# A change to a kernel

A Trainium2 kernel in Tile. Each change is traced through the code before it is run; then its result is given, and at the end why.

## The inputs

From the reference program:

~~~python
D_MODEL = 2048
BATCH = 1
SEQ = 256
DEPTH = 1
CHUNK = 64
GLA_HEADS = 4
GLA_DK = D_MODEL // 2 // GLA_HEADS
GLA_DV = D_MODEL // GLA_HEADS
GLA_RANK = 16
GLA_TAU = 16.0
GMLP_BLOCK = 128
GMLP_GROUPS = 4
GMLP_DG = D_MODEL // GMLP_GROUPS
D_FF = ((8 * D_MODEL + 3 * 256 - 1) // (3 * 256)) * 256
PLE_DIM = 256
ALPHA = (2 * DEPTH) ** 0.25
BETA = (8 * DEPTH) ** -0.25
LN_EPS = 1e-5
SPLIT_SIZES = (
    GLA_HEADS * GLA_DK,
    GLA_HEADS * GLA_DK,
    GLA_HEADS * GLA_DV,
    GLA_HEADS * GLA_DV,
    GLA_HEADS * GLA_RANK,
    D_MODEL,
    D_MODEL,
    D_MODEL,
    D_MODEL,
)
D_IN = sum(SPLIT_SIZES)
kernel_name = "hybrid_gla_gmlp_deepnorm_block"
_first_inputs = setup_inputs
_narrow_inputs = setup_inputs
~~~

The reference program's inputs, by name, type and shape:

~~~text
x: float32 [1, 256, 2048]
p: float32 [1, 1, 256, 256]
ln0_g: float32 [2048]
ln0_b: float32 [2048]
w_in: float32 [1, 2048, 14400]
b_in: float32 [1, 14400]
w_f2: float32 [1, 4, 16, 256]
b_f2: float32 [1, 4, 256]
gla_norm_g: float32 [1, 4, 512]
gmlp_ln_g: float32 [1, 4, 512]
gmlp_ln_b: float32 [1, 4, 512]
w_s: float32 [1, 4, 128, 128]
b_s: float32 [1, 4, 128]
w_o: float32 [1, 2048, 2048]
ln1_g: float32 [1, 2048]
ln1_b: float32 [1, 2048]
w_gu: float32 [1, 2048, 11264]
w_down: float32 [1, 5632, 2048]
w_pg: float32 [1, 2048, 2048]
b_pg: float32 [1, 2048]
w_pu: float32 [1, 256, 2048]
ln2_g: float32 [1, 2048]
ln2_b: float32 [1, 2048]
~~~

## The kernel

This version passes the check below. Parts that the changes do not touch are left out, as marked.

~~~python
from collections import deque
from contextlib import ExitStack
import concourse.bass as bass
import concourse.tile as tile
from concourse import mybir
from concourse.masks import make_identity
from concourse._compat import with_exitstack
F32 = mybir.dt.float32
F32R = mybir.dt.float32r
AF = mybir.ActivationFunctionType
ALU = mybir.AluOpType
P = 128
D = 2048
S = 256
NT = S // P
KT = D // P
CH = 64
NCH = S // CH
H = 4
DK = 256
DV = 512
R = 16
DFF = 5632
# ... lines 24 to 33 stand in the diff
TAU = 16.0
C_Q, C_K, C_V, C_OG, C_FG, C_U, C_Z, C_GA, C_GB = (
    0, 1024, 2048, 4096, 6144, 6208, 8256, 10304, 12352)
@with_exitstack
def block_kernel(ctx: ExitStack, tc: tile.TileContext, x, p, ln0_g, ln0_b, w_in, b_in, w_f2, b_f2,
                 gla_norm_g, gmlp_ln_g, gmlp_ln_b, w_s, b_s, w_o, ln1_g, ln1_b, w_gu, w_down,
                 w_pg, b_pg, w_pu, ln2_g, ln2_b, out):
# ... lines 41 to 43 left out
    p, w_in, b_in, w_f2, b_f2 = p[0, 0], w_in[0], b_in[0], w_f2[0], b_f2[0]
    gla_g = gla_norm_g[0].rearrange("h v -> (h v)")
    gm_g = gmlp_ln_g[0].rearrange("h v -> (h v)")
    gm_b = gmlp_ln_b[0].rearrange("h v -> (h v)")
    w_s, b_s, w_o, w_gu, w_down = w_s[0], b_s[0], w_o[0], w_gu[0], w_down[0]
    w_pg, b_pg, w_pu = w_pg[0], b_pg[0], w_pu[0]
    ln1_g, ln1_b, ln2_g, ln2_b = ln1_g[0], ln1_b[0], ln2_g[0], ln2_b[0]
    const = ctx.enter_context(tc.tile_pool(name="const", bufs=1))
    big = ctx.enter_context(tc.tile_pool(name="big", bufs=NSLOT))
    tmp = ctx.enter_context(tc.tile_pool(name="tmp", bufs=4))
    sm = ctx.enter_context(tc.tile_pool(name="sm", bufs=4))
    pacc = ctx.enter_context(tc.tile_pool(name="pacc", bufs=5, space=bass.MemoryType.PSUM))
    paux = ctx.enter_context(tc.tile_pool(name="paux", bufs=3, space=bass.MemoryType.PSUM))
    def slot(name, dt=F32):
        return big.tile([P, 2048], dt, tag="big", name=name)
    def t2(name):
        return tmp.tile([P, CB], F32, tag="t2", name=name, bufs=NT2)
    def tr(name):
        return tmp.tile([P, CB], F32R, tag="t2", name=name, bufs=NT2)
# ... lines 63 to 66 left out
    class Feat:
        def __init__(self, name, per=8, lo_apart=True):
            self.name, self.per, self.tiles = name, per, {}
        def _tile(self, i):
            if i not in self.tiles:
                if self.per == 8:
                    self.tiles[i] = (slot(f"{self.name}h{i}", F32R), slot(f"{self.name}l{i}", F32R))
                else:
                    b = slot(f"{self.name}{i}", F32R)
                    self.tiles[i] = (b[:, :1024], b[:, 1024:])
            return self.tiles[i]
        def at(self, k, a=0, b=S, n=1):
            o = (k % self.per) * S
            return tuple(x[:, o + a:o + b] for x in self._tile(k // self.per))
        def group(self, k, n):
            o = (k % self.per) * S
            return tuple(x[:, o:o + n * S].rearrange("p (k s) -> p k s", s=S)
                         for x in self._tile(k // self.per))
    rows_t = {}
# ... lines 86 to 92 stand in the diff
    xs = [slot(f"xs{t}") for t in range(NT)]
    for t in range(NT):
        for c in range(D // XC):
            nc.sync.dma_start(xs[t][:, c * XC:(c + 1) * XC],
                              x[t * P:(t + 1) * P, c * XC:(c + 1) * XC])
    ident = const.tile([P, P], F32, name="ident")
    make_identity(nc, ident)
    mhalf = const.tile([P, 4], F32, name="mhalf")
    nc.vector.memset(mhalf, -0.5)
# ... lines 102 to 105 left out
    def load_rows(name, parts):
# ... lines 107 to 110 left out
        for key, src in parts:
            n = src.shape[0] // P
            eng = nc.scalar if name == "rows1" else nc.sync
            eng.dma_start(rows[r0:r0 + n, :], src.rearrange("(t q) -> t q", q=P))
            ROW[key] = (name, r0)
# ... lines 116 to 118 left out
    ROWS2 = [("bqk", b_in[0:2048]), ("bf2", b_f2.rearrange("h d -> (h d)")), ("ln1g", ln1_g),
             ("ln1b", ln1_b), ("bs", b_s.rearrange("g i -> (g i)")), ("bfg", b_in[C_FG:C_FG + P])]
    rows1 = load_rows("rows1", ROWS1)
    def col(key, i, n=P):
        name, r0 = ROW[key]
        return cols[name][:n, r0 + i:r0 + i + 1]
    steps = []
    halves = []
    G = {}
    jobs = deque()
    state = {"load": 0, "split": 0, "use": 0, "raw": 0, "hl": 0}
    limit = {"raw": 3, "hl": 4}
    pair_open = {}
    pending = []
    def flush():
        while pending:
            pending.pop()()
# ... lines 136 to 140 left out
    class Raw:
        def __init__(self):
            self.tile, self.left, self.name = None, 0, f"raw{len(halves)}"
    def add_half(raw, q, src, nk, ncol):
        halves.append((raw, q, src, nk, ncol))
        return len(halves)
    def add_step(split, use, need, free_raw=(), free_hl=None, hl=1):
        steps.append({"split": split, "use": use, "need": need, "free_raw": free_raw, "hl": hl,
                      "free_hl": 0, "out": None})
        i = len(steps) - 1
        if hl and free_hl is None:
            steps[i]["free_hl"] += 1
        return i
    def add_chunk(src, nk, ncol, consume, free_hl=None):
        if pair_open:
            raw, q = pair_open.pop("x"), 1
        else:
            raw, q = Raw(), 0
            pair_open["x"] = raw
        need = add_half(raw, q, src, nk, ncol)
        n = nk * ncol
        def split():
            return cut(raw.tile[:, q * 1024:q * 1024 + n], f"w{need}", n)
        return add_step(split, lambda w: consume(w[:, :n], w[:, 1024:1024 + n]), need,
                        (raw,) if q else (), free_hl)
    def cut(src, name, n=1024):
        w = slot(f"{name}_s", F32R)
        hi, lo = w[:, :n], w[:, 1024:1024 + n]
        if len(src.shape) == 3:
            hi, lo = (x.rearrange("p (a c) -> p a c", a=src.shape[1]) for x in (hi, lo))
        nc.scalar.activation(hi, src, AF.Copy)
        nc.vector.tensor_tensor(out=lo, in0=src, in1=hi.bitcast(F32), op=ALU.subtract)
        return w
    def load_one():
        raw, q, src, nk, ncol = halves[state["load"]]
        if raw.tile is None:
            raw.tile = slot(raw.name)
            state["raw"] += 1
        nc.sync.dma_start(raw.tile[:, q * 1024:q * 1024 + nk * ncol].rearrange(
# ... lines 180 to 184 left out
    def split_one():
        st = steps[state["split"]]
# ... lines 187 to 189 left out
        state["hl"] += st["hl"]
        state["raw"] -= len(st["free_raw"])
        state["split"] += 1
    def split_ready():
        return state["split"] < len(steps) and (
            state["hl"] + steps[state["split"]]["hl"] <= limit["hl"])
    def ahead(nload, nsplit):
        while state["load"] < min(nload, len(halves)):
            load_one()
        while state["split"] < min(nsplit, len(steps)):
            split_one()
    pre = {}
    def before(c, fn):
        pre.setdefault(c, []).append(fn)
    def later(n, fn):
        before(state["use"] + n, fn)
    def consume(c):
        assert c == state["use"] and c < state["split"], (c, state)
        st = steps[c]
        st["use"](st["out"])
        state["hl"] -= st["free_hl"]
        state["use"] = c + 1
    def pump(upto=None):
        end = len(steps) if upto is None else upto
        while state["use"] < end:
# ... lines 215 to 217 left out
            while True:
                if state["split"] <= c or split_ready():
                    if state["split"] < len(steps):
# ... lines 221 to 223 left out
                        continue
# ... lines 225 to 229 left out
    def wcols(w, c0, n=CB):
        return w[:, c0:c0 + n].rearrange("(kt p) c -> p kt c", p=P)
    def mm3(ps, xh, xl, wh, wl, start, stop, **kw):
        nc.tensor.matmul(ps, lhsT=xh, rhs=wh, start=start, stop=False, **kw)
        nc.tensor.matmul(ps, lhsT=xl, rhs=wh, start=False, stop=False, **kw)
        nc.tensor.matmul(ps, lhsT=xh, rhs=wl, start=False, stop=stop, **kw)
    def token_block(src, nk, xT, evac, name, held=None, halves=False):
        flush()
# ... lines 238 to 240 left out
        def one(i, n, t, c0=0, c1=CB, ps=None):
            hi, lo = st["w"][i]
            ps = st["ps"][t] if ps is None else ps
# ... lines 244 to 251 left out
        def mk(i):
            def consume(hi, lo):
                if i == 0:
                    st["ps"] = [acc(f"{name}_{t}") for t in range(NT)]
# ... lines 256 to 259 left out
                if final:
                    if keep:
                        evac(0, st["ps"][0])
                    else:
                        jobs.append(lambda: evac(0, st["ps"][0]))
                if not keep:
                    one(i, size(i), 1)
                elif i == h1_ - 1 and halves:
                    for j in range(2):
# ... lines 269 to 275 stand in the diff
                if final and not halves:
                    jobs.append(lambda: evac(1, st["ps"][1]))
            return consume
        for i in range(nchunk):
            keep = h0_ <= i < h1_
            n = add_chunk(src[:, i * KC:i * KC + size(i), :], size(i), CB, mk(i),
                          keep if keep else None)
            if keep and i == h1_ - 1:
                steps[n]["free_hl"] += h1_ - h0_
    def sums(xT, s, name):
        full = slot(f"{name}_full")
        per = xT.per
        for k in range(0, 2 * s, per):
            n = min(per, 2 * s - k)
            h, l = xT.group(k, n)
            nc.vector.tensor_tensor(out=full[:, k * S:(k + n) * S].rearrange("p (k s) -> p k s", s=S),
                                    in0=h.bitcast(F32), in1=l.bitcast(F32), op=ALU.add)
        v = full[:, :2 * s * S].rearrange("p (k o t m) -> p k o t m", o=2, t=2, m=P)
        a11, a12, a21, a22 = v[:, :, 0, 0], v[:, :, 1, 0], v[:, :, 0, 1], v[:, :, 1, 1]
        n = 4 * s * P
        f = slot(f"{name}_f")
        q = f[:, :n].rearrange("p (i k m) -> p i k m", i=4, m=P)
        nc.vector.scalar_tensor_tensor(out=q[:, 0], in0=a21, scalar=-1.0, in1=a22, op0=ALU.mult,
                                       op1=ALU.subtract)
        nc.vector.scalar_tensor_tensor(out=q[:, 1], in0=q[:, 0], scalar=-1.0, in1=a11, op0=ALU.mult,
                                       op1=ALU.subtract)
        nc.vector.tensor_tensor(out=q[:, 2], in0=a11, in1=a21, op=ALU.subtract)
        nc.vector.tensor_tensor(out=q[:, 3], in0=a12, in1=q[:, 1], op=ALU.subtract)
        if 2 * n <= 2048:
            w = slot(f"{name}_s", F32R)
            hi, lo = w[:, :n], w[:, 1024:1024 + n]
        else:
            hi, lo = slot(f"{name}_sh", F32R)[:, :n], slot(f"{name}_sl", F32R)[:, :n]
        nc.scalar.activation(hi, f[:, :n], AF.Copy)
        nc.vector.tensor_tensor(out=lo, in0=f[:, :n], in1=hi.bitcast(F32), op=ALU.subtract)
        return tuple(x.rearrange("p (i k m) -> p i k m", i=4, m=P) for x in (hi, lo))
    def pair_block(srcs, nk, xT, evacs, name, s, sT):
        npair = nk // 2
        st, B, wb = {}, {}, {}
        left = {"C11": npair, "C21": npair, "C12": npair, "C22": npair - s}
# ... lines 316 to 319 left out
        def mul(key, x, w):
            first = key not in B
            if first:
                B[key] = acc(f"{name}_{key}")
            ps = B[key]
            for j, ((xh, xl), (wh, wl)) in enumerate(zip(x, w)):
                for n, (a, b) in enumerate(((xh, wh), (xl, wh), (xh, wl))):
                    nc.tensor.matmul(ps, lhsT=a, rhs=b, start=first and j == 0 and n == 0,
                                     stop=n == 2, skip_group_check=True)
        def seed(key):
            B[key] = acc(f"{name}_{key}")
            with tc.high_priority(offset=SOON):
                nc.scalar.activation(B[key], B["C12"], AF.Copy)
        def keep(key, nm):
            st[nm] = t2(f"{name}_{nm}")
            with tc.high_priority(offset=SOON):
                nc.scalar.activation(st[nm], B[key], AF.Copy)
# ... lines 337 to 343 left out
        def done(key):
            left[key] -= 1
            if left[key] == 0:
                t, c = int(key[1]) - 1, int(key[2]) - 1
                jobs.append(lambda: evacs[c](t, B[key], st.get({"C21": "v", "C22": "p7"}.get(key))))
        def q(i, j, n=1):
            return raws[i].tile[:, j * CB:(j + n) * CB]
        def sa(i):
            add_half(raws[i], 0, srcs[0][:, 2 * i:2 * i + 2, :], 2, CB)
            need_of[i] = add_half(raws[i], 1, srcs[1][:, 2 * i:2 * i + 2, :], 2, CB)
# ... lines 354 to 392 left out
        def sd(i):
# ... lines 394 to 428 left out
        else:
            todo = [flush] + [f for x in zip(c0, c1) for f in x]
# ... lines 431 to 433 left out
    def soon(n, fn):
        before(len(steps) + n, fn)
    def pairs(w, c0, xT, evac, name, s, sT, bs=(0, 2), vecs=()):
        for b in bs:
            for key, src, o in vecs:
                soon(8, lambda key=key, src=src, o=o, b=b: rowvec(key, src, o, b))
            pair_block((wcols(w, c0 + b * CB), wcols(w, c0 + (b + 1) * CB)), KT, xT,
                       (evac(b), evac(b + 1)), f"{name}{b}", s, sT)
    def rstd_of(var, n, name, eps_scale=None):
        v = sm.tile([P, 4], F32, tag="rs", name=f"{name}_v", bufs=6)
        if eps_scale is None:
            nc.vector.tensor_scalar(out=v[:, :n], in0=var, scalar1=EPS, scalar2=None, op0=ALU.add)
        else:
            nc.vector.tensor_scalar(out=v[:, :n], in0=var, scalar1=eps_scale, scalar2=EPS,
                                    op0=ALU.mult, op1=ALU.add)
        r = sm.tile([P, 4], F32, tag="rs", name=f"{name}_r", bufs=6)
        nc.gpsimd.tensor_tensor(out=r[:, :n], in0=v[:, :n], in1=mhalf[:, :n], op=ALU.pow)
        return r
    def ln_stats_part(stats, j, src):
        nc.vector.bn_stats(out=stats[:, j, :], in_=src)
    def ln_finish(stats, n, name):
        mv = sm.tile([P, 2], F32, tag="mv", name=f"{name}_mv", bufs=6)
        nc.vector.bn_aggr(out=mv, in_=stats[:, :n, :])
        return mv, rstd_of(mv[:, 1:2], 1, name)
    def stats_tile(name):
        return sm.tile([P, 4, 6], F32, tag="st", name=name, bufs=6)
    def transpose4(src, name):
        ps = aux(name)
        for i in range(4):
            nc.tensor.transpose(ps[:, i * P:(i + 1) * P], src[:, i * P:(i + 1) * P], ident)
        return ps
    def split_to(src, xT, k0, t, eng=nc.vector):
        oh, ol = (x[:, :, t * P:(t + 1) * P] for x in xT.group(k0, 4))
        pv = src.rearrange("p (k s) -> p k s", s=P)
        nc.scalar.activation(oh, pv, AF.Copy)
        eng.tensor_tensor(out=ol, in0=pv, in1=oh.bitcast(F32), op=ALU.subtract)
    def affine(eng, out, in_, key, k):
        if eng is nc.scalar:
            nc.scalar.activation(out, in_, AF.Identity, bias=col(key + "b", k), scale=col(key + "g", k))
        else:
            eng.tensor_scalar(out=out, in0=in_, scalar1=col(key + "g", k),
                              scalar2=col(key + "b", k), op0=ALU.mult, op1=ALU.add)
    def turn_gain(ps, key, c, name, eng):
        a = t2(name)
        for i in range(4):
            sl = slice(i * P, (i + 1) * P)
            affine(eng, a[:, sl], ps[:, sl], key, c * 4 + i)
        return a
    def ln_turn(src, xT, t, c, key, name):
        ps = transpose4(src[t][:, c * CB:(c + 1) * CB], f"{name}_ps{t}_{c}")
        a = turn_gain(ps, key, c, f"{name}_{t}_{c}", nc.scalar if c == 3 else nc.vector)
        split_to(a, xT, c * 4, t)
    def pair_ps(src, k0, name):
        ps = aux(f"{name}_ps{k0}")
        for i in range(2):
            for t in range(NT):
                nc.tensor.transpose(ps[:, i * S + t * P:i * S + (t + 1) * P],
                                    src[t][:, (k0 + i) * P:(k0 + i + 1) * P], ident)
        return ps
    def pair_gain(ps, k0, key, name, eng):
        a = t2(f"{name}_{k0}")
        for i in range(2):
            sl = slice(i * S, (i + 1) * S)
            affine(eng, a[:, sl], ps[:, sl], key, k0 + i)
        return a
    def pair_split(a, xT, k0):
        xh, xl = xT.at(k0, 0, 2 * S)
        nc.scalar.activation(xh, a, AF.Copy)
        nc.vector.tensor_tensor(out=xl, in0=a, in1=xh.bitcast(F32), op=ALU.subtract)
    def ln_norm(src, dst, st, name):
        mv, r = ln_finish(st, 4, name)
        nc.vector.tensor_scalar(out=dst, in0=src, scalar1=mv[:, 0:1], scalar2=r[:, 0:1],
                                op0=ALU.subtract, op1=ALU.mult)
    def residual(g, b, c, name):
        gt, bt = rowvec(f"{name}g", g, 0, c), rowvec(f"{name}b", b, 0, c)
        for t in range(NT):
            y = h0[t][:, c * CB:(c + 1) * CB]
            nc.gpsimd.tensor_tensor(out=y, in0=y, in1=gt, op=ALU.mult)
            nc.gpsimd.tensor_tensor(out=y, in0=y, in1=bt, op=ALU.add)
    h0 = xs
    h0T = Feat("h0T")
    st0 = [stats_tile(f"st0_{t}") for t in range(NT)]
    def turn_rows(name, rows):
        ps = aux(f"{name}_ps")
# ... lines 518 to 520 left out
        ps = aux(name)
# ... lines 522 to 524 left out
    def wf_job():
        wf = G["wf"] = slot("wf")[:64, :H * DK]
# ... lines 527 to 529 left out
    def ws_job():
        ws = t2("ws")
        nc.sync.dma_start(ws.rearrange("p (g j) -> p g j", g=4), w_s.rearrange("g i j -> i g j"))
        ps = aux("wsT_ps")
        for g in range(4):
            nc.tensor.transpose(ps[:, g * P:(g + 1) * P], ws[:, g * P:(g + 1) * P], ident)
        wt = t2("wsT")
        nc.scalar.activation(wt, ps, AF.Copy)
# ... lines 538 to 555 stand in the diff
    before(14, lambda: turn_rows("rows2", G["rows2"]))
    before(14, wf_job)
    before(26, ws_job)
    def start():
        mv, r, nb = [None] * NT, [None] * NT, [None] * NT
        def stats(t, c0, c1):
            for c in range(c0, c1):
                ln_stats_part(st0[t], c, xs[t][:, c * CB:(c + 1) * CB])
        def norm_dve(t):
            nb[t] = sm.tile([P, 1], F32, tag="nb", name=f"ln0_nb{t}")
            nc.vector.scalar_tensor_tensor(out=nb[t], in0=mv[t][:, 0:1], scalar=-1.0,
                                           in1=r[t][:, 0:1], op0=ALU.mult, op1=ALU.mult)
            nc.vector.tensor_scalar(out=h0[t][:, :1024], in0=h0[t][:, :1024], scalar1=mv[t][:, 0:1],
                                    scalar2=r[t][:, 0:1], op0=ALU.subtract, op1=ALU.mult)
        def norm_act(t):
            for c in (2, 3):
                sl = slice(c * CB, (c + 1) * CB)
                nc.scalar.activation(h0[t][:, sl], h0[t][:, sl], AF.Identity, bias=nb[t],
                                     scale=r[t][:, 0:1])
        def quad(t, c=0):
            return transpose4(h0[t][:, c * CB:(c + 1) * CB], f"h0t_ps{t}_{c}")
# ... lines 577 to 596 left out
        split_to(a0, h0T, 0, 0, nc.gpsimd)
        q1 = quad(1)
        ps = pair_ps(h0, 4, "h0t")
# ... lines 600 to 602 left out
        split_to(a1, h0T, 0, 1, nc.gpsimd)
        pair_split(a, h0T, 4)
        consume(0)
        for c in range(1, 8):
            k0 = 2 * c + 4
            if k0 < KT:
# ... lines 609 to 612 left out
            if k0 < KT:
                a = pair_gain(ps, k0, "ln0", "h0t", nc.vector if c % 2 else nc.scalar)
                ahead(c + 4, c + 2)
                pair_split(a, h0T, k0)
# ... lines 617 to 621 left out
    def fg_consume(i):
        def consume(hi, lo):
# ... lines 624 to 626 left out
            for k in range(8):
                kk = i * 8 + k
                mm3(ps, hi[:, k * P:(k + 1) * P], lo[:, k * P:(k + 1) * P],
                    *h0T.at(kk), kk == 0, kk == KT - 1)
# ... lines 631 to 634 left out
    for i in range(2):
        add_chunk(wcols(w_in, C_FG, P)[:, i * 8:(i + 1) * 8, :], 8, P, fg_consume(i))
    def decay_logits():
        G["qk"] = [slot("qT"), slot("kT")]
        G["dec"] = [slot("dmn"), slot("dlg")]
        mn, lg = G["dec"]
        for i in range(4):
# ... lines 642 to 646 left out
            for j in range(2):
                tl = 2 * i + j
                pj = ps[:, j * S:(j + 1) * S]
                nc.scalar.activation(lg[:, tl * S:(tl + 1) * S], pj, AF.Abs,
                                     bias=col("bf2", tl))
                nc.vector.tensor_scalar(out=mn[:, tl * S:(tl + 1) * S], in0=pj,
                                        scalar1=col("bf2", tl), scalar2=0.0,
                                        op0=ALU.add, op1=ALU.min)
    def decay_log(i):
        lg = G["dec"][1]
        sl = slice((i % 2) * 1024, (i % 2 + 1) * 1024)
        if i < 2:
            nc.scalar.activation(lg[:, sl], lg[:, sl], AF.Exp, scale=-1.0)
        else:
            nc.scalar.activation(lg[:, sl], lg[:, sl], AF.Ln, bias=1.0)
    def decay_scan(tl):
        mn, lg = G["dec"]
        for n in range(NCH):
            a = slice(tl * S + n * CH, tl * S + (n + 1) * CH)
            nc.vector.tensor_tensor_scan(out=mn[:, a], data0=mn[:, a], data1=lg[:, a],
                                         initial=0.0, op0=ALU.add, op1=ALU.subtract)
    def decay_ends():
        cum = G["dec"][0].rearrange("p (t n c) -> p t n c", n=NCH, c=CH)
        be = const.tile([P, 8, NCH], F32, name="be")
        nc.vector.tensor_copy(be, cum[:, :, :, CH - 1])
        es = const.tile([P, 8, NCH, NCH], F32, name="es")
        nc.vector.memset(es, 0.0)
        for m in range(NCH - 1):
            nc.vector.tensor_copy(es[:, :, m, m + 1], be[:, :, m + 1])
# ... lines 676 to 683 stand in the diff
        sl = slice(i * 1024, (i + 1) * 1024)
# ... lines 685 to 691 stand in the diff
            later(n, lambda i=i: decay_log(i))
        for i in range(8):
            later(9 + i, lambda i=i: decay_scan(i))
        later(17, decay_ends)
        for i in range(2):
            later(18 + 2 * i, lambda i=i: decay_exp(i))
    def feat_block(c0, evac, name):
        st = {}
        src = wcols(w_in, c0)
        def mk(i):
            def consume(hi, lo):
                if i == 0:
                    st["ps"] = [pacc.tile([P, CB], F32, tag="acc", name=f"{name}_{t}")
                                for t in range(2)]
                for k in range(KC):
                    kk = i * KC + k
                    for f in range(4):
                        o = k * CB + f * P
                        ps = st["ps"][f // 2][:, (f % 2) * S:(f % 2 + 1) * S]
                        mm3(ps, hi[:, o:o + P], lo[:, o:o + P], *h0T.at(kk),
                            kk == 0 and f % 2 == 0, kk == KT - 1, skip_group_check=True)
                if i == KT // KC - 1:
                    for f in range(2):
                        jobs.append(lambda f=f: evac(f, st["ps"][f]))
            return consume
        for i in range(KT // KC):
            add_chunk(src[:, i * KC:(i + 1) * KC, :], KC, CB, mk(i))
    def q_evac(b):
        def evac(f, ps):
            for j in range(2):
                tl = b * 4 + f * 2 + j
                nc.scalar.activation(G["qk"][0][:, tl * S:(tl + 1) * S], ps[:, j * S:(j + 1) * S],
                                     AF.Identity, bias=col("bqk", tl))
        return evac
    def k_evac(b):
        def evac(f, ps):
            for j in range(2):
                tl = b * 4 + f * 2 + j
                nc.vector.scalar_tensor_tensor(
                    out=G["qk"][1][:, tl * S:(tl + 1) * S], in0=ps[:, j * S:(j + 1) * S],
                    scalar=col("bqk", 8 + tl),
                    in1=G["dec"][1][:, tl * S:(tl + 1) * S], op0=ALU.add, op1=ALU.mult)
            if b == 1 and f == 1:
                for h in range(H):
                    jobs.append(lambda h=h: gla_query(h))
                    jobs.append(lambda h=h: gla_scores(h))
                    jobs.append(lambda h=h: gla_out(h))
        return evac
# ... lines 740 to 743 left out
    def gla_query(h):
        if h == 0:
            G["g3"] = slot("g3")
        u = h % 2
        hs = slice(2 * h, 2 * h + 2)
        g3, es = G["g3"], G["es"]
# ... lines 750 to 753 left out
        for m in (0, 2):
            nc.vector.tensor_tensor(out=kp[:, :, m, :], in0=kT[:, :, m, :],
                                    in1=es[:, hs, m, m + 1].unsqueeze(2).broadcast_to([P, 2, CH]),
                                    op=ALU.mult)
            nc.scalar.activation(kp[:, :, m + 1, :], kT[:, :, m + 1, :], AF.Copy)
        nc.scalar.activation(qs[:, :, 0, :], qT[:, :, 1, :], AF.Copy)
        for n in (2, 3):
            nc.vector.tensor_tensor(out=qs[:, :, n - 1, :], in0=qT[:, :, n, :],
                                    in1=es[:, hs, 1, n].unsqueeze(2).broadcast_to([P, 2, CH]),
                                    op=ALU.mult)
    def gla_scores(h):
# ... lines 765 to 770 left out
        ps = aux(f"sc_ps{h}")
# ... lines 772 to 782 left out
        for r, a, b in ((P, CH, S), (P, S + 3 * CH, 2 * S), (CH, 0, CH),
                        (CH, S + 2 * CH, S + 3 * CH)):
            nc.scalar.activation(sc[:r, a:b], ps[:r, a:b], AF.Copy, scale=DK ** -0.5)
        sh, sl = tr(f"sch{h}"), tr(f"scl{h}")
        nc.scalar.activation(sh, sc, AF.Copy)
        nc.vector.tensor_tensor(out=sl, in0=sc, in1=sh.bitcast(F32), op=ALU.subtract)
        G["sc", h] = tuple(x.rearrange("p (j i) -> p j i", j=2) for x in (sh, sl))
    def gla_out(h):
        if h == 0:
            G["ya"] = [slot(f"ya{t}") for t in range(NT)]
        (sh, sl), (vh, vl), ya = G["sc", h], G["v"], G["ya"]
        gbc = rowvec("glag", gla_g, 0, h)
        hs = slice(h * DV, (h + 1) * DV)
        ss = sm.tile([P, 4], F32, tag="ss", name=f"ss{h}")
        pso = []
        for t in range(NT):
            po = aux(f"o_ps{h}_{t}")
            for j in range(t + 1):
                ts = slice(t * P, (t + 1) * P)
                mm3(po, sh[:, j, ts], sl[:, j, ts], vh[j][:, hs], vl[j][:, hs], j == 0, j == t)
            junk = t2(f"sq{h}_{t}")
# ... lines 804 to 806 left out
        for t in range(NT):
            nc.vector.scalar_tensor_tensor(out=ya[t][:, hs], in0=pso[t], scalar=r[:, t:t + 1],
                                           in1=gbc, op0=ALU.mult, op1=ALU.mult)
    def biased(t, ps, key, src, c0, b, add=None):
        a = t2(f"a_{key}{b}_{t}")
        if add is not None:
            nc.vector.tensor_tensor(out=a, in0=ps, in1=add, op=ALU.add)
            ps = a
        nc.vector.tensor_tensor(out=a, in0=ps, in1=rowvec(f"b_{key}", src, c0, b), op=ALU.add)
        return a
    def og_evac(b):
        def evac(t, ps, add=None):
            a = biased(t, ps, "og", b_in, C_OG, b, add)
            nc.scalar.activation(a, a, AF.Silu)
# ... lines 821 to 828 stand in the diff
    n_act = len(steps) - 2
# ... lines 830 to 835 stand in the diff
                G["yb"] = [slot(f"yb{t}") for t in range(NT)]
            a = biased(t, ps, "z", b_in, C_Z, b, add)
            nc.scalar.activation(a, a, AF.Gelu)
            st = stats_tile(f"zst{b}_{t}")
# ... lines 840 to 849 stand in the diff
                nc.scalar.activation(ah, a, AF.Copy)
                nc.vector.tensor_tensor(out=al, in0=a, in1=ah.bitcast(F32), op=ALU.subtract)
                w.extend((ah, al))
            def mix():
                ah, al = w
                po = aux(f"sg{b}_{t}")
                gs = slice(b * P, (b + 1) * P)
                mm3(po, wsT[0][:, gs], wsT[1][:, gs], ah, al, True, True)
                nc.scalar.activation(G["yb"][t][:, b * CB:(b + 1) * CB], po, AF.Identity,
                                     bias=col("bs", b))
# ... lines 860 to 866 stand in the diff
            nc.scalar.activation(a, a, fn)
# ... lines 868 to 874 stand in the diff
            if "mT" not in G:
                G["mT"] = Feat("mT")
            a = biased(t, ps, "ga", b_in, C_GA, b, add)
            nc.scalar.activation(a, a, AF.Sigmoid)
            cs = slice(b * CB, (b + 1) * CB)
            nc.vector.tensor_tensor(out=a, in0=a, in1=G["ya"][t][:, cs], op=ALU.mult)
            nc.vector.tensor_tensor(out=a, in0=a, in1=G["yb"][t][:, cs], op=ALU.add)
            def tr():
                split_to(transpose4(a, f"mtp{b}_{t}"), G["mT"], b * 4, t)
            jobs.append(tr)
        return evac
    before(len(steps), lambda: limit.update(raw=3, hl=4))
    pairs(w_in, C_GA, h0T, ga_evac, "ga", S_GA, s0, (0,), [("b_ga", b_in, C_GA)])
    soon(2, lambda: rowvec("b_ga", b_in, C_GA, 2))
    for b in range(2, 4):
        token_block(wcols(w_in, C_GA + b * CB), KT, h0T, ga_evac(b), f"ga{b}")
    st1 = [stats_tile(f"st1_{t}") for t in range(NT)]
    def wo_evac(b):
        def evac(t, ps, add=None):
            r = h0[t][:, b * CB:(b + 1) * CB]
            nc.vector.scalar_tensor_tensor(out=r, in0=r, scalar=ALPHA, in1=ps, op0=ALU.mult, op1=ALU.add)
            if add is not None:
                nc.vector.tensor_tensor(out=r, in0=r, in1=add, op=ALU.add)
            ln_stats_part(st1[t], b, r)
# ... lines 899 to 905 stand in the diff
        def __init__(self, x):
            self.x = x
        def at(self, k, a=0, b=S):
            return tuple(x[:, k * S + a:k * S + b] for x in self.x)
    def p_job():
        pT = tr("pT0"), tr("pT1")
# ... lines 912 to 914 left out
        ps = aux("pT_ps")
# ... lines 916 to 920 left out
        nc.vector.tensor_tensor(out=pT[1], in0=ps, in1=pT[0].bitcast(F32), op=ALU.subtract)
    before(len(steps) - 16, p_job)
    def pu_evac(b):
        def evac(t, ps):
            if "pu" not in G:
                G["pu"] = [slot(f"pu{t}") for t in range(NT)]
            nc.scalar.activation(G["pu"][t][:, b * CB:(b + 1) * CB], ps, AF.Copy)
        return evac
    for b in range(4):
        token_block(wcols(w_pu, b * CB), 2, lambda: G["pT"], pu_evac(b), f"pu{b}")
    n_pu = len(steps)
    h1T = {}
    def h1T_get():
        return h1T["x"]
    def turn1(t, c):
        if "x" not in h1T:
            h1T["x"] = Feat("h1T")
        ln_turn(h0, h1T["x"], t, c, "ln1", "h1t")
    for c in range(4):
        before(n_pu - 2 + c // 2, lambda c=c: turn1(0, c))
        before(n_pu + 1 + min(c, 2), lambda c=c: turn1(1, c))
    r1 = h0
    def s1():
        return G["s1"]
    def pg_evac(b):
        def evac(t, ps, add=None):
            cs = slice(b * CB, (b + 1) * CB)
            a = biased(t, ps, "pg", b_pg, 0, b, add)
            nc.scalar.activation(a, a, AF.Sigmoid)
            nc.vector.tensor_tensor(out=a, in0=a, in1=G["pu"][t][:, cs], op=ALU.mult)
            nc.vector.scalar_tensor_tensor(out=r1[t][:, cs], in0=r1[t][:, cs], scalar=ALPHA, in1=a,
                                           op0=ALU.mult, op1=ALU.add)
        return evac
    silu_t = {}
    def gate_evac(j):
        def evac(t, ps, add=None):
            a = t2(f"gt{j}_{t}")
            if add is not None:
                nc.vector.tensor_tensor(out=a, in0=ps, in1=add, op=ALU.add)
                ps = a
            nc.scalar.activation(a, ps, AF.Silu)
            silu_t[(j, t)] = a
        return evac
    def up_evac(j, part, k0):
        def evac(t, ps, add=None):
            if ("act", part) not in G:
                G["act", part] = Feat(f"act{part}_", 4)
            act = G["act", part]
            a = silu_t.pop((j, t))
            if add is not None:
                u = t2(f"up{j}_{t}")
                nc.vector.tensor_tensor(out=u, in0=ps, in1=add, op=ALU.add)
                ps = u
            nc.vector.tensor_tensor(out=a, in0=a, in1=ps, op=ALU.mult)
            def tr():
                split_to(transpose4(a, f"atp{j}_{t}"), act, k0, t)
            jobs.append(tr)
        return evac
    st2 = [sm.tile([P, 8, 6], F32, tag="st8", name=f"st2_{t}", bufs=2) for t in range(NT)]
    def load_gb2():
        G["gb2"] = [slot(f"gb2_{i}") for i in range(2)]
        nc.sync.dma_start(G["gb2"][0], ln2_g.partition_broadcast(P))
        nc.sync.dma_start(G["gb2"][1], ln2_b.partition_broadcast(P))
    def ln2_out(t):
# ... lines 985 to 987 left out
        nb = sm.tile([P, 1], F32, tag="nb", name=f"ln2_nb{t}")
        nc.vector.scalar_tensor_tensor(out=nb, in0=mv[:, 0:1], scalar=-1.0, in1=r[:, 0:1],
                                       op0=ALU.mult, op1=ALU.mult)
        for c in (3, 0, 1, 2):
            sl = slice(c * CB, (c + 1) * CB)
            if c == 3:
                nc.scalar.activation(y[:, sl], y[:, sl], AF.Identity, bias=nb, scale=r[:, 0:1])
                nc.gpsimd.tensor_tensor(out=y[:, sl], in0=y[:, sl], in1=g[:, sl], op=ALU.mult)
                nc.gpsimd.tensor_tensor(out=y[:, sl], in0=y[:, sl], in1=b[:, sl], op=ALU.add)
            else:
                nc.vector.scalar_tensor_tensor(out=y[:, sl], in0=y[:, sl], scalar=mv[:, 0:1],
                                               in1=g[:, sl], op0=ALU.subtract, op1=ALU.mult)
                nc.vector.scalar_tensor_tensor(out=y[:, sl], in0=y[:, sl], scalar=r[:, 0:1],
                                               in1=b[:, sl], op0=ALU.mult, op1=ALU.add)
            if c != 3:
# ... lines 1003 to 1012 stand in the diff
                if b == 3 and c1 == CB:
                    ln2_out(t)
        return evac
# ... lines 1016 to 1042 stand in the diff
        pump(n_act)
    pump()
    run_jobs(100)
_INS = ["x", "p", "ln0_g", "ln0_b", "w_in", "b_in", "w_f2", "b_f2", "gla_norm_g", "gmlp_ln_g",
        "gmlp_ln_b", "w_s", "b_s", "w_o", "ln1_g", "ln1_b", "w_gu", "w_down", "w_pg", "b_pg",
        "w_pu", "ln2_g", "ln2_b"]
_OUTS = [((1, 256, 2048), "float32")]
def kernel(**inputs):
# ... lines 1051 to 1062 left out
    for i, (shape, dtype) in enumerate(_OUTS):
# ... lines 1064 to 1070 left out
~~~

## The check

Each version is built for the chip and then run in the instruction-level simulator with its race detector on. The run must end, and the outputs must be finite and agree with the reference within bounds. A version can fail by a data race, a semaphore race, a deadlock, NaN or inf, wrong values, a read of memory that it has not written, or a refusal by the build. The simulator fills memory that was never written with NaN and refuses most reads of bytes that still belong to an earlier tile. Tile gives a tile its slot at its first write; tiles of one tag take their slots in the order in which the code first writes them, while other ready work may be reordered; a deadlock over slots is found when the kernel is built. The race detector takes semaphore waits and drains, with what follows from them, as order. Queue order serves between TensorE's matmuls and transposes, except in the row-tile case below; on another engine it does not order a compute instruction's write after an earlier compute instruction's read, whatever the distance. It also counts as data races, when nothing orders them, two engines on one PSUM bank and 32-partition quadrant, reads included; two matmuls from different row tiles of one tiling mode into one bank and quadrant; and two Pool instructions in which different Q7 cores both read or both write the same 16 partitions, the cores being counted from each operand's start partition. A wait on an engine's compute instruction covers its earlier compute instructions. Most reads of SBUF or PSUM bytes last written under another tensor's name are refused, padding included.

## Change 1, to the kernel above

~~~diff
--- before.py
+++ after.py
@@ -24,10 +24,10 @@
 CB = 512
 XC = 1024
 KC = 2
-S_IN, S_Z, S_GA, S_PG, S_FF = 2, 0, 2, 2, 3
+S_V, S_IN, S_U0, S_GA, S_WO, S_PG, S_FF, S_DN = 2, 2, 0, 2, 2, 0, 3, 1
 SOON = 150
-NSLOT = 21
-NT2 = 9
+NSLOT = 22
+NT2 = 7
 ET = mybir.EngineType
 ALPHA = 2.0 ** 0.25
 EPS = 1e-5
@@ -86,7 +86,7 @@
     def rowvec(key, src, c0, b):
         k = key, b // 2
         if k not in rows_t:
-            rows_t[k] = tmp.tile([P, 2 * CB], F32, tag="bc", name=f"{key}{b // 2}", bufs=3)
+            rows_t[k] = tmp.tile([P, 2 * CB], F32, tag="bc", name=f"{key}{b // 2}", bufs=2)
             o = c0 + b // 2 * 2 * CB
             nc.sync.dma_start(rows_t[k], src[o:o + 2 * CB].partition_broadcast(P))
         return rows_t[k][:, b % 2 * CB:(b % 2 + 1) * CB]
@@ -269,7 +269,7 @@
                         ps = st["ps"][1] if j == 0 else acc(f"{name}_1b")
                         for ii in range(h0_, h1_):
                             one(ii, size(ii), 1, j * 256, (j + 1) * 256, ps)
-                        evac(1, ps, j)
+                        evac(1, ps, half=j)
                 elif i == h1_ - 1:
                     for ii in range(h0_, h1_):
                         one(ii, size(ii), 1)
@@ -538,18 +538,32 @@
         nc.vector.memset(wt.rearrange("p (g i) -> p g i", g=4)[CH:P, :, 0:CH], 0.0)
         nc.scalar.activation(wsT[0], wt, AF.Copy)
         nc.vector.tensor_tensor(out=wsT[1], in0=wt, in1=wsT[0].bitcast(F32), op=ALU.subtract)
+    def s0():
+        return G["s0"]
     def v_evac(b):
         def evac(t, ps, add=None):
             if "v" not in G:
                 G["v"] = [[slot(f"v{i}_{tt}", F32R) for tt in range(NT)] for i in range(2)]
             a = t2(f"av{b}_{t}")
+            if add is not None:
+                nc.vector.tensor_tensor(out=a, in0=ps, in1=add, op=ALU.add)
+                ps = a
             nc.vector.tensor_tensor(out=a, in0=ps, in1=rowvec("bv", b_in, C_V, b), op=ALU.add)
             vh, vl = (x[t][:, b * CB:(b + 1) * CB] for x in G["v"])
             nc.scalar.activation(vh, a, AF.Copy)
             nc.vector.tensor_tensor(out=vl, in0=a, in1=vh.bitcast(F32), op=ALU.subtract)
         return evac
-    for b in range(4):
+    for b in range(2):
         token_block(wcols(w_in, C_V + b * CB), KT, h0T, v_evac(b), f"v{b}", held=(0, 2) if b == 0 else None)
+    if S_V:
+        before(len(steps) - 4, lambda: G.update(s0=sums(h0T, S_V, "sv")))
+        before(len(steps), lambda: limit.update(raw=4, hl=5))
+        pairs(w_in, C_V, h0T, v_evac, "v", S_V, s0, (2,), [("bv", b_in, C_V)])
+        flush()
+        before(len(steps), lambda: limit.update(raw=3, hl=4))
+    else:
+        for b in range(2, 4):
+            token_block(wcols(w_in, C_V + b * CB), KT, h0T, v_evac(b), f"v{b}")
     for c in range(4):
         before(30 + 5 * c, lambda c=c: residual(ln0_g, ln0_b, c, "ln0"))
     before(10, lambda: G.update(rows2=load_rows("rows2", ROWS2)))
@@ -676,8 +690,8 @@
             for n in range(m + 2, NCH):
                 nc.vector.tensor_tensor(out=es[:, :, m, n], in0=es[:, :, m, n - 1], in1=be[:, :, n],
                                         op=ALU.add)
-        nc.scalar.activation(es, es, AF.Exp, scale=1.0 / TAU)
         G["es"], G["be"] = es, be
+        later(3, lambda: nc.scalar.activation(es, es, AF.Exp, scale=1.0 / TAU))
     def decay_exp(i):
         (mn, lg), be = G["dec"], G["be"]
         n = 4 * NCH
@@ -685,7 +699,7 @@
         bev = be.rearrange("p t n -> p (t n)")[:, i * n:(i + 1) * n].unsqueeze(2).broadcast_to([P, n, CH])
         m = mn[:, sl].rearrange("p (g c) -> p g c", c=CH)
         nc.vector.tensor_tensor(out=m, in0=bev, in1=m, op=ALU.subtract)
-        nc.scalar.activation(lg[:, sl], mn[:, sl], AF.Exp, scale=1.0 / TAU)
+        later(3, lambda: nc.scalar.activation(lg[:, sl], mn[:, sl], AF.Exp, scale=1.0 / TAU))
     def decay_steps():
         later(2, decay_logits)
         for i, n in enumerate((4, 5, 7, 8)):
@@ -821,8 +835,6 @@
             y = G["ya"][t][:, b * CB:(b + 1) * CB]
             nc.vector.tensor_tensor(out=y, in0=y, in1=a, op=ALU.mult)
         return evac
-    def s0():
-        return G["s0"]
     soon(4, lambda: rowvec("b_og", b_in, C_OG, 0))
     for b in range(2):
         token_block(wcols(w_in, C_OG + b * CB), KT, h0T, og_evac(b), f"og{b}")
@@ -830,6 +842,15 @@
     before(len(steps) - 3, lambda: G.update(s0=sums(h0T, S_IN, "s0")))
     before(len(steps), lambda: limit.update(raw=4, hl=5))
     pairs(w_in, C_OG, h0T, og_evac, "og", S_IN, s0, (2,), [("b_og", b_in, C_OG)])
+    def gm_row(i, b):
+        k = "gm", b // 2
+        if k not in G:
+            G[k] = slot(f"gm{b // 2}")
+            for j, src in enumerate((gm_g, gm_b)):
+                o = b // 2 * 1024
+                nc.sync.dma_start(G[k][:, j * 1024:(j + 1) * 1024],
+                                  src[o:o + 1024].partition_broadcast(P))
+        return G[k][:, i * 1024 + b % 2 * CB:i * 1024 + (b % 2 + 1) * CB]
     def z_evac(b):
         def evac(t, ps, add=None):
             if b == 0 and t == 0:
@@ -840,10 +861,10 @@
             nc.vector.bn_stats(out=st[:, 0, :], in_=a)
             mv, r = ln_finish(st, 1, f"zln{b}_{t}")
             nc.vector.scalar_tensor_tensor(out=a, in0=a, scalar=mv[:, 0:1],
-                                           in1=rowvec("gmg", gm_g, 0, b), op0=ALU.subtract,
+                                           in1=gm_row(0, b), op0=ALU.subtract,
                                            op1=ALU.mult)
             nc.vector.scalar_tensor_tensor(out=a, in0=a, scalar=r[:, 0:1],
-                                           in1=rowvec("gmb", gm_b, 0, b), op0=ALU.mult, op1=ALU.add)
+                                           in1=gm_row(1, b), op0=ALU.mult, op1=ALU.add)
             w = []
             def parts():
                 ah, al = tr(f"zh{b}_{t}"), tr(f"zl{b}_{t}")
@@ -860,7 +881,10 @@
             later(7, parts)
             later(11, mix)
         return evac
-    pairs(w_in, C_Z, h0T, z_evac, "z", S_Z, s0, (0, 2), [("b_z", b_in, C_Z), ("gmg", gm_g, 0), ("gmb", gm_b, 0)])
+    soon(8, lambda: gm_row(0, 0))
+    pairs(w_in, C_Z, h0T, z_evac, "z", 0, s0, (0,), [("b_z", b_in, C_Z)])
+    soon(8, lambda: gm_row(0, 2))
+    pairs(w_in, C_Z, h0T, z_evac, "z", 0, s0, (2,), [("b_z", b_in, C_Z)])
     def yb_evac(key, c0, b, fn):
         def evac(t, ps, add=None):
             a = biased(t, ps, key, b_in, c0, b, add)
@@ -868,7 +892,9 @@
             y = G["yb"][t][:, b * CB:(b + 1) * CB]
             nc.vector.tensor_tensor(out=y, in0=y, in1=a, op=ALU.mult)
         return evac
-    pairs(w_in, C_U, h0T, lambda b: yb_evac("u", C_U, b, AF.Gelu), "u", S_IN, s0, (0, 2), [("b_u", b_in, C_U)])
+    pairs(w_in, C_U, h0T, lambda b: yb_evac("u", C_U, b, AF.Gelu), "u", S_U0, s0, (0,), [("b_u", b_in, C_U)])
+    pairs(w_in, C_U, h0T, lambda b: yb_evac("u", C_U, b, AF.Gelu), "u", S_IN, s0, (2,),
+          [("b_u", b_in, C_U)])
     pairs(w_in, C_GB, h0T, lambda b: yb_evac("gb", C_GB, b, AF.Sigmoid), "gb", S_IN, s0, (0, 2), [("b_gb", b_in, C_GB)])
     def ga_evac(b):
         def evac(t, ps, add=None):
@@ -899,7 +925,12 @@
             if b == 3:
                 ln_norm(h0[t], h0[t], st1[t], f"ln1_{t}")
         return evac
-    for b in range(4):
+    before(len(steps) - 5, lambda: G.update(sm=sums(G["mT"], S_WO, "sm")))
+    before(len(steps), lambda: limit.update(raw=4, hl=5))
+    pairs(w_o, 0, lambda: G["mT"], wo_evac, "wo", S_WO, lambda: G["sm"], (0,))
+    flush()
+    before(len(steps), lambda: limit.update(raw=3, hl=4))
+    for b in range(2, 4):
         token_block(wcols(w_o, b * CB), KT, lambda: G["mT"], wo_evac(b), f"wo{b}",
                     held=(4, 8) if b == 3 else None)
     class PT:
@@ -1003,10 +1034,12 @@
                 nc.sync.dma_start(out[t * P:(t + 1) * P, sl], y[:, sl])
         nc.sync.dma_start(out[t * P:(t + 1) * P, 3 * CB:], y[:, 3 * CB:])
     def down_evac(b, last):
-        def evac(t, ps, half=None):
+        def evac(t, ps, add=None, half=None):
             c0, c1 = (0, CB) if half is None else (half * 256, (half + 1) * 256)
             r = r1[t][:, b * CB:(b + 1) * CB]
             nc.vector.tensor_tensor(out=r[:, c0:c1], in0=r[:, c0:c1], in1=ps[:, c0:c1], op=ALU.add)
+            if add is not None:
+                nc.vector.tensor_tensor(out=r, in0=r, in1=add, op=ALU.add)
             if last:
                 for c in range(c0, c1, 256):
                     nc.vector.bn_stats(out=st2[t][:, (b * CB + c) // 256, :], in_=r[:, c:c + 256])
@@ -1016,27 +1049,39 @@
     for c in range(4):
         soon(5 + 3 * c, lambda c=c: residual(ln1_g, ln1_b, c, "ln1"))
     soon(3, lambda: rowvec("b_pg", b_pg, 0, 0))
-    for b in range(2):
+    for b in range(4):
+        if b == 2:
+            soon(3, lambda: rowvec("b_pg", b_pg, 0, 2))
         token_block(wcols(w_pg, b * CB), KT, h1T_get, pg_evac(b), f"pg{b}",
                     held=(0, 4) if b == 0 else None)
-    before(len(steps) - 4, lambda: G.update(s1=sums(h1T["x"], S_FF, "s1")))
-    before(len(steps), lambda: limit.update(raw=S_FF + 2, hl=5))
-    pairs(w_pg, 0, h1T_get, pg_evac, "pg", S_PG, s1, (2,), [("b_pg", b_pg, 0)])
+    before(len(steps) - 8, lambda: G.update(s1=sums(h1T["x"], S_FF, "s1")))
     j = 0
     for part, npair in enumerate((3, 3, 3, 2)):
         k_first = j * 4
+        before(len(steps), lambda: limit.update(raw=S_FF + 2, hl=5))
         for i in range(npair):
             pair_block((wcols(w_gu, j * CB), wcols(w_gu, DFF + j * CB)), KT, h1T_get,
                        (gate_evac(j), up_evac(j, part, i * 4)), f"gu{j}", S_FF, s1)
             j += 1
         before(len(steps) + (npair - 1) * 2, lambda: run_jobs(100))
-        for b in range(4):
-            src = w_down[k_first * P:(k_first + npair * 4) * P, b * CB:(b + 1) * CB].rearrange(
-                "(kt p) c -> p kt c", p=P)
+        src = [w_down[k_first * P:(k_first + npair * 4) * P, b * CB:(b + 1) * CB].rearrange(
+            "(kt p) c -> p kt c", p=P) for b in range(4)]
+        act = lambda part=part: G["act", part]
+        if S_DN:
+            before(len(steps) - 6, lambda part=part: G.update(sd=sums(G["act", part], S_DN, f"sd{part}")))
+            before(len(steps), lambda: limit.update(raw=4, hl=5))
+        for b in (0, 2):
+            if S_DN and (part < 3 or b == 0):
+                pair_block(src[b:b + 2], npair * 4, act,
+                           (down_evac(b, part == 3), down_evac(b + 1, part == 3)),
+                           f"dn{part}_{b}", S_DN, lambda: G["sd"])
+        if part < 3 and S_DN:
+            continue
+        for b in range(2 if S_DN else 0, 4):
             last = part == 3 and b == 3
             if last:
                 before(len(steps) - 6, load_gb2)
-            token_block(src, npair * 4, lambda part=part: G["act", part], down_evac(b, part == 3),
+            token_block(src[b], npair * 4, act, down_evac(b, part == 3),
                         f"dn{part}_{b}", held=(0, 4) if last else None, halves=last)
     pump(8)
     with tc.manual_schedule(engines={ET.Activation}):
~~~

### Trace

1. The hunks in order:
 - Constants: `NSLOT` 21 to 22, `NT2` 9 to 7, new `S_V`, `S_U0`, `S_WO`, `S_DN`; `S_PG` becomes 0.
 - `rowvec`: tag "bc" goes from 3 to 2 buffers.
 - `token_block`: `evac(1, ps, half=j)`.
 - v: `v_evac` takes `add`; blocks 2 and 3 go through `pairs` with `sums(h0T, 2, "sv")`.
 - Decay: the last three Exp activations move by `later(3, ...)`.
 - `s0` is defined earlier.
 - z: the gain and bias rows move from "bc" to "big" slots (`gm_row`).
 - u: block 0 with s=0, block 2 with s=2.
 - wo: blocks 0 and 1 go through `pairs` with `sm`.
 - `down_evac` takes `add`; pg becomes four token blocks; down becomes pair blocks with `sd`.

2. Space. A "big" tile is 2048*4 = 8192 bytes a partition, a "t2" tile 512*4 = 2048, a "bc" tile 1024*4 = 4096. The change is +8192 - 2*2048 - 4096 = 0. The SBUF total is unchanged, and no PSUM pool grows.

3. `sums` at its new sizes. For s=2 over per=8: the loop runs once with k=0, n=4; n=4*2*128=1024, 2n=2048, so one slot carries hi in 0:1024 and lo in 1024:2048. For s=1 over `act` (per=4): `range(0, 2, 4)` gives k=0, n=2; `group` yields 512 columns from each half; n=512, hi 0:512, lo 1024:1536. All bounds hold. Operands are SBUF float32 or float32r on VectorE and ScalarE, all starting at partition 0.

4. Who writes the sources? `sv` fires at step 16-4=12; `start()` fills h0T through k=15 while consuming steps 0 to 7. `sm` reads mT k=0..3, made by ga block 0, more than a block earlier. `sd` reads act k=0,1, made from pair i=0 of the part; it fires 6 steps before the end of the last pair of the part, and every part has at least two pairs. `s1` reads h1T k 0..5 late in pg. All are written first.

5. Does `s0` hand the wrong table to v? `G["s0"]` holds `sv` first and is replaced near the end of og's token blocks. `flush()` after the v pairs puts their deferred steps before fg, so the replacement is later. For `sd`, a deferred tail of part p runs within the next gate block, before the next `sd`. Both close.

6. `down_evac(b, last)(t, ps, add)`: `pair_block` passes the third argument positionally, now `add`. The only positional half was `evac(1, ps, j)`, now `half=j`. With `add`, `r` is the full 512 columns and half is None. The final statistics cover columns 0:512 in 256 steps, and `ln2_out` still comes only from b=3, a token block. `v_evac` with `add` writes `a`, then reads it as `ps`; same engine, dependency tracked by the framework.

7. Decay timing. es Exp now comes at 17+3=20, the lg Exps at 21 and 23, counted from the call. `k_evac` reads `lg`; its multiply must follow. Base needs `decay_exp(1)` at 20 before k block 1. The line that orders the q and k blocks is left out; with q first, k block 0 evacuates after about step 24, beyond 23. A k block between the q blocks would evacuate near 16, ahead of even the old time 18. So the delay holds. `es` is read only in `gla_query`, after k.

8. "bc" with two buffers: can it close a cycle? At pg the first writes are b_pg0, ln1g0, ln1b0, ln1g1, ln1b1, b_pg1. ln1b0 waits for b_pg0 or ln1g0. ln1g0's readers are the multiplications `y*gt` of c=0 and c=1, which need no `bt`; the c=1 multiplications are ready work that may go ahead on Pool. Then ln1b0 gets its slot and the additions release it. In v, bv1 (step 24) and ln0g0, ln0b0 (step 30) behave alike: the v evacuations need no ln0 row. glag1 waits for glag0, read by `gla_out(0)` and `(1)` only. No cycle is visible. ACT's fixed order up to `n_act` does not matter, since the residual runs on Pool.

9. "t2" with seven. In z, four `a` tiles, then `ah`, `al` each, with `mix` four steps after `parts`; up to 9 may be wanted in code order. Does the eighth block its own release? The matmuls in `mix` of the first evacuation need only its own `ah`, `al`, `wsT` and an aux bank, and z lies after `n_act`, so they may run ahead. The neighbouring u block 0 has s=0. In the gate blocks the visible demand is v, p7, two silu tiles and one u, 5, plus the next block's two keeps, 7. `keep` names inside the omitted lines cannot be counted.

10. "big" with 22. In gate blocks: h0 2, h1T 4, s1 2, act 2 before the third tile, raw 5, hl 5 = 20; `sums` needs two more at once (full and f): 22. Later act 3 and sd 1: 12 + 10 = 22. Part transition, with act 3 and sd 1 counted as still live under the deferred tail: 12 + 10 = 22 at most. In z: h0 2, h0T 4, ya 2, yb 2, s0 1, both gm rows 2, raw 4, hl 5 = 22. In v pairs: h0 2, h0T 4, v 4, sv 1, wf 1, 9 = 21. All fit.

11. The tightest is `sm`: h0 2, h0T 4, mT 4, ya 2, yb 2 = 14, raw 3, two temporaries = 19, leaving 3 for hl whose limit is 4. A step's callbacks come after the previous consume has freed one hl, if the omitted lines of `pump` run them before refilling; then 22. The order stands in left-out lines.

12. Down as a pair block: the last up evacuation of a part may sit in the deferred tail of its gate block, and act tile 2 is made by `run_jobs(100)` at L+(npair-1)*2. Could the new block read act before that? If normal pairs take two steps each, k=8 is pair 4, at L+6 or later, against a call at L+4; in part 3, k=4 is pair 2, against L+2. The place of `flush` in the s>0 order is left out, so this stays a risk without a printed fault.

13. `gm_row`: `soon(8)` writes both halves by DMA under one tile name before the z evacuations; index i*1024 + b%2*512 stays within 2048. `pair_open` is empty at the new v and wo `pair_block`s, since the token chunk counts before them are even.

14. Weighing. No printed line makes a certain fault. The riskiest new access is the down pair's read of the part's last act tile, covered by the `run_jobs(100)` line; next are the exact slot counts of steps 10 and 11. The space trade is exact and the argument changes agree. The forecast is a pass, with a deadlock over "big" or "t2" as the main alternative.

Verdict before the run: it passes the check (chance of passing: 64 in 100).

### Result

The version deadlocked.

~~~text
DeadlockException: Deadlock detected!
Tile ln0b0_822 (needed by I-823, InstDMACopy from kernel.py::91) is waiting for a slot of tag 'bc' of pool 'tmp' (bufs=2); all of that tag's slots are held by bv1_723, ln0g0_820.
If the tiles on a line above must be live at the same time, raise bufs= for their tag or give some of them another tag.
  line 1111, in kernel: with _tile.TileContext(nc) as tc:
~~~

## Trying a fix

The message says ln0b0 finds both "bc" slots held by bv1 and ln0g0. bv1 is written at step 24 for the v pair block and stays until its last evacuation. At step 30 `residual` takes `gt` (ln0g0) and `bt` (ln0b0) together. ln0g0 cannot go before the multiplications of c=1, which the code writes only at step 35, behind the blocked ln0b0. With `bufs=3` the three rows fitted; `bufs=2` set the fault off, and step 8 of the trace wrongly relied on the later multiplications overtaking. A repair must put every reader of a gain row before the bias row's first write. Done inside `residual`, this keeps the space trade and also mends the ln1 rows, where b_pg0, ln1g0 and ln1b0 meet in the same way.

~~~diff
--- before.py
+++ after.py
@@ -506,9 +506,10 @@
                                 op0=ALU.subtract, op1=ALU.mult)
     def residual(g, b, c, name):
-        gt, bt = rowvec(f"{name}g", g, 0, c), rowvec(f"{name}b", b, 0, c)
-        for t in range(NT):
-            y = h0[t][:, c * CB:(c + 1) * CB]
-            nc.gpsimd.tensor_tensor(out=y, in0=y, in1=gt, op=ALU.mult)
-            nc.gpsimd.tensor_tensor(out=y, in0=y, in1=bt, op=ALU.add)
+        for key, src, op in ((f"{name}g", g, ALU.mult), (f"{name}b", b, ALU.add)):
+            for cc in (c, c + 1):
+                row = rowvec(key, src, 0, cc)
+                for t in range(NT):
+                    y = h0[t][:, cc * CB:(cc + 1) * CB]
+                    nc.gpsimd.tensor_tensor(out=y, in0=y, in1=row, op=op)
     h0 = xs
     h0T = Feat("h0T")
@@ -565,5 +566,5 @@
         for b in range(2, 4):
             token_block(wcols(w_in, C_V + b * CB), KT, h0T, v_evac(b), f"v{b}")
-    for c in range(4):
+    for c in (0, 2):
         before(30 + 5 * c, lambda c=c: residual(ln0_g, ln0_b, c, "ln0"))
     before(10, lambda: G.update(rows2=load_rows("rows2", ROWS2)))
@@ -1047,5 +1048,5 @@
                     ln2_out(t)
         return evac
-    for c in range(4):
+    for c in (0, 2):
         soon(5 + 3 * c, lambda c=c: residual(ln1_g, ln1_b, c, "ln1"))
     soon(3, lambda: rowvec("b_pg", b_pg, 0, 0))
~~~

Beside bv1 or b_pg0 only one slot is now needed: each gain row is fully read before the bias row is written, and each bias row before the next gain row. Column block 1 moves to step 30 and to n_pu+5, still after its transposes, the last of which is called at n_pu+3. The hidden risk is "t2" with seven slots in z, where code order may want nine, then the exact "big" counts; both keep the chance moderate. Chance of passing: 60 in 100.

The patched version passed the check.

The pass confirms that emitting every gain multiplication before the bias row's first write breaks the cycle, and that seven "t2" tiles suffice here. The patched version was not run on a chip. The patch cures the fault and keeps the change. While another row holds a slot, the bias load can no longer overlap the multiplications. The "must" in "A repair must put every reader of a gain row before the bias row's first write" is too strict: the message also names a higher `bufs=` or another tag. The ln1 hunk was not tested alone. For column block 1, "the last of which is called at n_pu+3" is false: `turn1(1, 1)` is called at n_pu+2.

## Why change 1 failed

The rule is the message's own: tiles that must be live at the same time need that many `bufs`. A row is live from its first write to its last reader, and a reader emitted behind a blocked first write cannot be counted on to release its slot. Before the change, `bufs=3` gave each of the three rows its own slot. Which queue order kept the readers back is not named.

On a chip. The build stops while the instructions are being ordered, so no program exists and nothing reaches a chip.

The trace in hindsight. Step 8 went wrong. It reached this place and wrote "the c=1 multiplications are ready work that may go ahead on Pool" and "the v evacuations need no ln0 row". The first was said of pg and carried over to v by "behave alike"; the second is true as a dependency. The conclusion that no cycle is visible rests on the scheduler choosing to reorder; reordering was taken as a guarantee. Three live rows in two slots could be counted before the run, and the old value of 3 matched that count.

The same step closed the pg case by the same argument. In its old order that case was never shown to build with two buffers, since the build stopped at the `ln0` rows; the patched version orders the `ln1` rows in the same way as the `ln0` rows.

Step 14 took over the error: its "No printed line makes a certain fault" passes over the `bufs=2` line, and its main alternative names only "big" and "t2", not "bc".

The slot sums of steps 2 and 10 add up, and the step numbers in step 7 hold.

To carry over. When a change lowers `bufs` of a tag, count the tiles live together in code order at each first write, including a holder's later readers. A count above `bufs` should not be closed by the hope that later readers are scheduled early.
